# A change to a kernel

A Trainium2 kernel in Tile. Each change is traced through the code before it is run; then its result is given, and at the end why.

## The inputs

From the reference program:

~~~python
D_MODEL = 2048
BATCH = 1
SEQ = 256
DEPTH = 1
MIX_WIDTH = D_MODEL
HEAD_DIM = 128
ATTN_WIDTH = MIX_WIDTH // 2
ATTN_HEADS = ATTN_WIDTH // HEAD_DIM
POOL_WIDTH = MIX_WIDTH - ATTN_WIDTH
POOL_WINDOWS = (2, 4, 8, 16)
POOL_GROUPS = len(POOL_WINDOWS)
POOL_GROUP_WIDTH = POOL_WIDTH // POOL_GROUPS
IN_WIDTH = 3 * ATTN_WIDTH + POOL_WIDTH
MOBA_BLOCK = 256
MOBA_TOPK = 3
Q_CHUNK = 64
REL_BUCKETS = 32
REL_MAX_DIST = 1024
D_FF = 256 * ((8 * D_MODEL // 3 + 255) // 256)
CONV_WIDTH = 3
EPS = 1e-6
NEG = -1e30
kernel_name = 'hybrid_moba_pool_convffn'
_drawn_inputs = setup_inputs
def setup_inputs(seed: int = 0) -> dict:
    key = jax.random.key(seed)
    ks = jax.random.split(key, 16)
    f32 = jnp.float32
    nrm = lambda k, shape, s: jax.random.normal(k, shape, f32) * s
    return {
        'x': nrm(ks[0], (BATCH, SEQ, D_MODEL), 1.0),
        'attn_norm_g': 1.0 + nrm(ks[1], (DEPTH, D_MODEL), 0.02),
        'w_in': nrm(ks[2], (DEPTH, D_MODEL, IN_WIDTH), D_MODEL ** -0.5),
        'q_norm_g': 1.0 + nrm(ks[3], (DEPTH, HEAD_DIM), 0.02),
        'k_norm_g': 1.0 + nrm(ks[4], (DEPTH, HEAD_DIM), 0.02),
        'rel_bias': nrm(ks[5], (ATTN_HEADS, REL_BUCKETS), 0.5),
        'pool_w': nrm(ks[6], (DEPTH, POOL_GROUPS, POOL_GROUP_WIDTH, POOL_GROUP_WIDTH), POOL_GROUP_WIDTH ** -0.5),
        'pool_scale': 1.0 + nrm(ks[7], (DEPTH, POOL_WIDTH), 0.1),
        'w_out': nrm(ks[8], (DEPTH, MIX_WIDTH, D_MODEL), MIX_WIDTH ** -0.5),
        'ffn_norm_g': 1.0 + nrm(ks[9], (DEPTH, D_MODEL), 0.02),
        'w_up': nrm(ks[10], (DEPTH, D_MODEL, 2 * D_FF), D_MODEL ** -0.5),
        'conv_w': nrm(ks[11], (DEPTH, CONV_WIDTH, 2 * D_FF), CONV_WIDTH ** -0.5),
        'conv_b': nrm(ks[12], (DEPTH, 2 * D_FF), 0.01),
        'w_down': nrm(ks[13], (DEPTH, D_FF, D_MODEL), D_FF ** -0.5),
    }
def setup_inputs(seed=0):
    import zlib
    import numpy as np
    out = dict(_drawn_inputs(seed))
    spreads = {}
    factors = {'attn_norm_g': 4.403, 'q_norm_g': 8.0, 'k_norm_g': 8.0, 'ffn_norm_g': 4.177, 'conv_b': 8.0}
    for name, (base, spread) in spreads.items():
        noise = np.random.default_rng([zlib.crc32(name.encode()), seed]).standard_normal(out[name].shape)
        drawn = base * np.exp(spread * noise) if base else spread * noise
        out[name] = __import__('jax').numpy.asarray(drawn.astype(out[name].dtype))
    for name, factor in factors.items():
        out[name] = (out[name] * factor).astype(out[name].dtype)
    return out
~~~

## The kernel

This version passes the check below. Parts that the changes do not touch are left out, as marked.

~~~python
from contextlib import ExitStack
import numpy as np
import concourse.bass as bass
import concourse.tile as tile
from concourse import mybir
from concourse._compat import with_exitstack
F32 = mybir.dt.float32
F32R = mybir.dt.float32r
AF = mybir.ActivationFunctionType
OP = mybir.AluOpType
AX = mybir.AxisListType
P = 128
D = 2048
S = 256
NT = S // P
HD = 128
# ... lines 17 to 19 left out
NF = DFF // P
WINDOWS = (2, 4, 8, 16)
EPS = 1e-6
NEG = -1e30
L = 384
# ... lines 25 to 31 left out
C_FFN, C_PS, C_QG, C_KG, C_CW, C_CB = 0, 16, 24, 25, 26, 26 + 3 * 2 * NF
# ... lines 33 to 38 left out
STORED = ((0, 10, 0, 0, 0, 8), (0, 18, 0, 0, 2, 4), (0, 26, 0, 0, 4, 7), (0, 34, 0, 0, 6, 6), (0, 42, 0, 1, 0, 6), (0, 50, 0, 1, 2, 6), (1, 10, 1, 0, 0, 8), (1, 18, 1, 0, 2, 4), (1, 26, 1, 0, 4, 7), (1, 34, 1, 0, 6, 6), (1, 42, 1, 1, 0, 6), (1, 50, 1, 1, 2, 6), (2, 10, 2, 0, 0, 8), (2, 18, 2, 0, 2, 4), (2, 26, 2, 0, 4, 7), (2, 34, 2, 1, 1, 8))
HELD = (0, 4, 10)
KEPT = 12
HALVED = 2
TAIL = (10, 6)
SUMMED = {n: sorted(set(a + b)) for n, (a, b) in MIXED.items()}
OUT_MIXED = (1, 2, 4, 5)
OUT_SETS = {2: 1, 5: 1}
HEADS_MIXED = (3, 5, 6), (3, 4)
HEADS_SETS = {3: 1, 6: 1}, {3: 1, 4: 0}
HEADS_ORDER = range(0, KT, 2), (0, 2, 4, 6, 10, 8, 12, 14)
OUT_ORDER = (12, 14, 0, 2, 8, 4, 6, 10)
# ... lines 51 to 56 stand in the diff
        js = SUMMED[nq]
        wants = [("hid", 3 if g < len(js) and all(js[g] in m for m in MIXED[nq]) else 4)]
        wants += [("sx", 4)] if g < len(js) else []
        out.append([])
        for kind, n in wants:
            tag = next(t for t, (a, b) in free.items() if a + n <= b)
            out[-1].append((kind, tag, free[tag][0], n))
            free[tag][0] += n
    assert all(tag != "cl" or nq == 8 and g >= 6 for g, parts in enumerate(out) for _, tag, _, _ in parts), out
    return out
CELLS = {nq: cells(nq) for nq in MIXED}
def bucket(n):
# ... lines 69 to 74 left out
class Joined:
    def __init__(self, starts, *tiles):
        self.starts, self.tiles = starts, list(tiles)
    def __getitem__(self, i):
        ranged = isinstance(i[1], slice)
        t = sum((i[1].start if ranged else i[1]) >= k for k in self.starts) - 1
        d = self.starts[t]
        return self.tiles[t][(i[0], slice(i[1].start - d, i[1].stop - d) if ranged else i[1] - d) + tuple(i[2:])]
    def bitcast(self, dtype):
        return Joined(self.starts, *(t.bitcast(dtype) for t in self.tiles))
class Banks:
    def __init__(self, *tiles):
        self.tiles = tiles
# ... lines 88 to 90 left out
def layer(ctx: ExitStack, tc: tile.TileContext, xT, xtok, wts, par, rel_d, ident_d, icnt_d, out):
    nc = tc.nc
    ctx.enter_context(tc.manual_schedule())
    keep = ctx.enter_context(tc.tile_pool(name="keep", bufs=1))
    wpool = ctx.enter_context(tc.tile_pool(name="wpool", bufs=1))
    mm = ctx.enter_context(tc.tile_pool(name="mm", bufs=2, space=bass.MemoryType.PSUM))
    sm = ctx.enter_context(tc.tile_pool(name="sm", bufs=2, space=bass.MemoryType.PSUM))
    dram = ctx.enter_context(tc.tile_pool(name="dram", bufs=1, space=bass.MemoryType.DRAM))
    ectx = ExitStack()
    early = ectx.enter_context(tc.tile_pool(name="early", bufs=1))
    def acc(name):
        return mm.tile([P, 2, 512], F32, name=name, tag="acc")
    def aux(name):
        return mm.tile([P, 2, 512], F32, name=name, tag="aux", bufs=1)
    def small(name):
        return sm.tile([P, 512], F32, name=name, tag="small")
    def smalls(name):
        return Banks(small(name), small(name))
    pv = keep.tile([P, NPAR], F32, name="pv")
    def col(c):
        return pv[:, c:c + 1]
    raws, wparts, shift, late = {}, {}, {}, {}
    seven, stored = {}, {}
    def raw_tile():
        return wpool.tile([P, CH], F32, name="raw", tag="raw", bufs=RAWS)
    def load(c, pieces=1, j=0):
        if c not in raws:
            raws[c] = raw_tile()
        s = slice(j * CH // pieces, (j + 1) * CH // pieces)
# ... lines 120 to 134 left out
    held = {}
    def wpart(u, name):
        half = u % 2 ^ (u - u % 2 in seven)
        place = name, u // 2 % rings[name][0], half
        assert held.setdefault(place, u) == u or held[place] not in wparts
        held[place] = u
        return whole(u // 2, name)[:, half * HALF:(half + 1) * HALF]
    def raw(u):
        return raws[u // 2][:, (u % 2) * HALF:(u % 2 + 1) * HALF]
    def split_piece(u, lo, n, w=None):
# ... lines 145 to 147 left out
        w = raw(u)[:, lo:lo + n] if w is None else w
        nc.scalar.activation(wh, w, AF.Copy)
        nc.vector.tensor_tensor(wl, w, wh.bitcast(F32), op=OP.subtract)
    by_halves = {2}
    def raw_of(u):
        return raw(u - 1 if u - 1 in seven else u + 1 if u in seven else u)
    def split_high(u):
        wparts[u] = wpart(u, "wh"),
        nc.scalar.activation(wparts[u][0], raw_of(u), AF.Copy)
    def in_place(u):
        return u - u % 2 in seven and u // 2 not in stored
    def split_low(u):
        c = u // 2
        if in_place(u) or c in by_halves:
            nc.vector.tensor_tensor(wpart(u, "wl"), raw_of(u), wparts[u][0].bitcast(F32), op=OP.subtract)
# ... lines 163 to 166 left out
        else:
            nc.vector.tensor_tensor(whole(c, "wl"), raws[c], whole(c, "wh").bitcast(F32), op=OP.subtract)
# ... lines 169 to 178 left out
    def pair_sums(w, t13):
        nc.vector.tensor_tensor(t13, w[:, 512:1536], w[:, :1024], op=OP.subtract)
    def last_sums(w, t13):
        nc.vector.tensor_tensor(w[:, 1024:1536], w[:, 1024:1536], t13[:, :512], op=OP.subtract)
        nc.vector.tensor_tensor(w[:, 1536:], w[:, 1536:], w[:, 1024:1536], op=OP.subtract)
    def early_load(c):
        w = late["early"] = keep.tile([P, CH], F32, name="w", tag="cl")
        nc.sync.dma_start(w, wts[c])
    def early_sums():
        w = late["early"]
# ... lines 189 to 191 left out
    def early_store(c, part):
# ... lines 193 to 195 left out
        s = slice(0, HALF) if part == 0 else slice(HALF, 3 * HALF)
# ... lines 197 to 199 left out
    def both(parts, w, low=True):
        nc.scalar.activation(parts[0], w, AF.Copy)
        if low:
            nc.vector.tensor_tensor(parts[1], w, parts[0].bitcast(F32), op=OP.subtract)
    def only_low(parts, w):
        nc.vector.tensor_tensor(parts[1], w, parts[0].bitcast(F32), op=OP.subtract)
    def seven_high(u):
        if u // 2 in stored:
            return
        both(late["s"][seven[u]][1], raw(u + 1), low=False)
    def seven_low(u):
# ... lines 211 to 213 left out
        nc.vector.tensor_tensor(l, raw(u + 1), h.bitcast(F32), op=OP.subtract)
        release(u // 2)
    def release(c):
        raws.pop(c)
        next(loads, None)
    def tok_half(u, act, k0, ps, first, last):
        wh, wl = wparts.pop(u)
        for k in range(2):
            for n, (a, w) in enumerate(((0, wh), (1, wh), (0, wl))):
                for t in range(NT):
                    nc.tensor.matmul(ps[:, t, :], act[:, k0 + k, a, t * P:(t + 1) * P], w[:, k * 512:(k + 1) * 512],
                                     start=(first and k == 0 and n == 0), stop=(last and k == 1 and n == 2))
    def tok_tile(w, act, k, ps, first, last):
        for n, (a, i) in enumerate(((0, 0), (1, 0), (0, 1))):
            for t in range(NT):
                nc.tensor.matmul(ps[:, t, :], act[:, k, a, t * P:(t + 1) * P], w[i],
                                 start=(first and n == 0), stop=(last and n == 2))
    def feat_mm(ps, wh, wl, act, ks, first, last):
        for n, (ws, k) in enumerate(ks):
            nc.tensor.matmul(ps, wh[:, ws], act[:, k, :, :],
                             start=(first and n == 0), stop=False, skip_group_check=True)
            nc.tensor.matmul(ps[:, S:], wl[:, ws], act[:, k, 0, :], start=False,
                             stop=(last and n == len(ks) - 1), skip_group_check=True)
    def feat_sum(ps, wh, wl, act, ks, first, last):
        for n, (ws, k) in enumerate(ks):
            for i, (w, a) in enumerate(((wh, 0), (wh, 1), (wl, 0))):
                nc.tensor.matmul(ps, w[:, ws], act[:, k, a, :], start=(first and n == 0 and i == 0),
                                 stop=(last and n == len(ks) - 1 and i == 2))
    def feat_half(u, act, k0, ps, first, last):
        wh, wl = wparts.pop(u)
        for m in range(2):
            feat_mm(ps[:, m, :], wh, wl, act,
                    [(slice(k * 256 + m * P, k * 256 + (m + 1) * P), k0 + k) for k in range(4)],
# ... lines 247 to 253 left out
    def c_tiles(name, tail):
        return Joined((0, KEPT), c_head(name), c_tail(tail))
# ... lines 256 to 259 left out
    xsq = keep.tile([P, 2, 4 * S], F32, name="xsq", tag="cl"), early.tile([P, 2, 4 * S], F32, name="xsq", tag="s0")
    ident = keep.tile([P, P], F32, name="ident")
# ... lines 262 to 269 left out
    def load_xT(k0, k1):
        c = slice((k0 - 1) * S, (k1 - 1) * S) if k0 else slice(G0, W0 + 512)
        nc.sync.dma_start(xboth[:, c], xT[:, c])
    PAIRS = range(6, KT, 2)
    def x_high(k):
        nc.scalar.activation(xh[:, k, 0, :], xin(k), AF.Copy, scale=gain(k))
    def x_low(k):
        nc.vector.scalar_tensor_tensor(xh[:, k, 1, :], xin(k), gain(k),
                                       xh[:, k, 0, :].bitcast(F32), op0=OP.mult, op1=OP.subtract)
# ... lines 279 to 283 left out
    ps = small("ps_start")
# ... lines 285 to 297 left out
    nc.vector.tensor_scalar(xh[:, 0, 0, :], xin(0), gain(0), None, op0=OP.mult)
# ... lines 299 to 313 left out
    rel = early.tile([NH, 32], F32, name="rel")
    rsb = early.tile([NH, L], F32, name="rsb", tag="e", bufs=2)
    icnt = early.tile([P, 4, S], F32, name="icnt")
    band = dram.tile([NH, BAND, L], F32, name="band")
    def load_consts():
        nc.sync.dma_start(pv, par)
        nc.sync.dma_start(rel, rel_d)
        nc.sync.dma_start(ident, ident_d)
    def load_late():
        nc.sync.dma_start(icnt, icnt_d)
    def bias_rows():
        nc.gpsimd.memset(rsb, NEG)
        nc.gpsimd.tensor_copy(rsb[:, S - 16:S], rel[:, 16:])
        runs = {}
        for m in range(S - 16):
            runs.setdefault(bucket(S - 1 - m), []).append(m)
# ... lines 330 to 347 stand in the diff
    def mean_sq(dst, ps):
        nc.vector.tensor_scalar(dst, ps, 1.0 / D, EPS, op0=OP.mult, op1=OP.add)
    st = {}
    few = keep.tile([P, ROW - 16], F32, name="few")
    qs = few[:, :1]
    e1 = keep.tile([P, NT], F32, name="e1")
    r1 = keep.tile([P, NT], F32, name="r1")
    rrow = keep.tile([P, S], F32, name="rrow", tag="rrow")
    xsum = early.tile([P, S], F32, name="xsum")
    def squares(a, n0, n1):
        return xsq[a // 2][:, a % 2, n0:n1]
    def square(a):
        n = min(4 * S, G0 - 4 * a * S)
        nc.scalar.activation(squares(a, 0, n), xboth[:, 4 * a * S:4 * a * S + n], AF.Square)
        if n < 4 * S:
            nc.scalar.activation(squares(a, n, 4 * S), xin(0), AF.Square)
    def add_squares(a, b, n):
        nc.vector.tensor_tensor(squares(a, 0, n), squares(a, 0, n), b, op=OP.add)
    def stats1():
        ps = small("ps_row")
        nc.tensor.matmul(ps[:, :S], ones, xsum, start=True, stop=True)
        t = early.tile([P, S], F32, name="trow")
        mean_sq(t, ps[:, :S])
        t1 = early.tile([P, NT], F32, name="t1")
        d = early.tile([P, P], F32, name="diag")
        for h in range(NT):
            nc.vector.tensor_tensor_reduce(d, t[:, h * P:(h + 1) * P], ident, 1.0, 0.0, op0=OP.mult, op1=OP.add,
                                           accum_out=t1[:, h:h + 1])
        nc.vector.tensor_scalar(e1, t1, EPS, None, op0=OP.mult)
        rsqrt(r1, t1, NT, early, "n")
        nc.vector.tensor_scalar(qs, col(C_QG), HD ** -0.5, None, op0=OP.mult)
        st["trow"] = t
# ... lines 380 to 448 stand in the diff
        nc.gpsimd.memset(t_[:, :, :PAD], 0.0)
    def each(ps):
        return (0, 1) if isinstance(ps, Banks) else (slice(0, 2),)
    def halves_high(dst, ps):
        for m in each(ps):
            nc.scalar.activation(dst[:, m, :], ps[:, m, S:], AF.Copy)
    def halves_low(dst, ps):
        for m in each(ps):
            nc.vector.tensor_tensor(dst[:, m, :], ps[:, m, :S], dst[:, m, :], op=OP.add)
    def add_halves(dst, ps):
        halves_high(dst, ps)
        halves_low(dst, ps)
    def pool_window(ps, g):
        s = early.tile([P, 2, S], F32, name="pst", tag=("sq", "hn")[g % 2])
        eng = nc.gpsimd if g else nc.vector
        add_halves(s, ps)
        eng.tensor_tensor(pa[0][:, :, PAD:], s, rrow[:, None, :].to_broadcast([P, 2, S]), op=OP.mult)
        cur, d, i = pa[0], 1, 1
        while d < WINDOWS[g]:
            nxt = pa[i]
            eng.tensor_tensor(nxt[:, :, PAD:], cur[:, :, PAD:], cur[:, :, PAD - d:PAD + S - d], op=OP.add)
            cur, d, i = nxt, 2 * d, 3 - i
        eng.tensor_tensor(s, cur[:, :, PAD:], icnt[:, g:g + 1, :].to_broadcast([P, 2, S]), op=OP.mult)
        eng.tensor_tensor(s, s, pa[0][:, :, PAD:], op=OP.subtract)
        st["win", g] = s
    def pool_mixed(g):
        s = st.pop(("win", g))
        c = slice(8 + 2 * g, 10 + 2 * g)
        nc.scalar.activation(st["cat"][:, c, 0, :], s, AF.Copy)
        nc.vector.tensor_tensor(st["cat"][:, c, 1, :], s, st["cat"][:, c, 0, :].bitcast(F32), op=OP.subtract)
    def pool_half(u, g0):
        wh, wl = wparts.pop(u)
        cat = st["cat"]
        for i in range(2):
            g = g0 - i
            if g == 1:
                ps = [small("ps_pool")[:, :S] for m in range(2)]
            else:
                t = (aux if g == 2 else acc)("ps_pool")
                ps = [t[:, m, :S] for m in range(2)]
            for m in range(2):
                feat_sum(ps[m], wh, wl, cat,
                         [(slice((2 * i + k) * 256 + m * P, (2 * i + k) * 256 + (m + 1) * P), 8 + 2 * g + k)
                          for k in range(2)], True, True)
            st["pool", i] = ps
        for i in range(2):
            g, ps = g0 - i, st.pop(("pool", i))
            parts = [(8 + 2 * g + m, ps[m], col(C_PS + 2 * g + m)) for m in range(2)]
            for k, src, gc in parts:
                nc.scalar.activation(cat[:, k, 0, :], src, AF.Copy, scale=gc)
            for k, src, gc in parts:
                nc.vector.scalar_tensor_tensor(cat[:, k, 1, :], src, gc, cat[:, k, 0, :].bitcast(F32),
                                               op0=OP.mult, op1=OP.subtract)
# ... lines 502 to 504 left out
    def tok_block(act, ks, post, alloc=acc):
        box, runs = {}, []
        for i, k0 in enumerate(ks):
# ... lines 508 to 516 left out
    def v_blocks():
        box, runs = {}, []
        for i, tiles in enumerate(V_TILES):
            def run(u, i=i, tiles=tiles):
                if i == 0:
                    box["ps"] = [acc("ps_v") for b in range(2)][::-1]
                w = wparts.pop(u)
                for j, (k, b) in enumerate(tiles):
                    tok_tile([p[:, j * 512:(j + 1) * 512] for p in w], xh, k, box["ps"][b], k == 0, k == KT - 1)
# ... lines 526 to 529 left out
    def feat_block(act, post, alloc=acc):
        box, runs = {}, []
        for i, k0 in enumerate(XK):
# ... lines 533 to 541 left out
    def after(u, f):
        hooks.append((u, f))
# ... lines 544 to 549 left out
    def open_temps(down):
# ... lines 551 to 553 left out
        late["temps"] = late["ctx"].enter_context(tc.tile_pool(name="temps", bufs=1))
        if down:
            late["s"][1] = seven_tiles(late["temps"], 1)
    def open_heads():
        hs = keep.tile([P, 3 + len(HEADS_MIXED[0]), 1024], F32R, name="hs", tag="c")
        late["s"] = [seven_tiles(early, 0), [[hs[:, 0, :512], hs[:, 0, 512:]], [hs[:, 1, :], hs[:, 2, :]]]]
        late["sx"] = [hs[:, 3 + i, :].rearrange("p (n a t) -> p n a t", n=4, a=2)
                      for i in range(len(HEADS_MIXED[0]))]
    def open_late():
        ectx.close()
        pool = ctx.enter_context(tc.tile_pool(name="late", bufs=1))
        late["pool"] = pool
        late["x2"] = pool.tile([P, NT, D], F32, name="x2")
# ... lines 567 to 571 left out
        late["ss"] = few[:, 8:16].rearrange("p (t b) -> p t b", t=NT)
    def add_to_x2(ps, b, t, c=slice(0, 512)):
        x2 = late["x2"][:, t, b * 512:(b + 1) * 512][:, c]
        nc.vector.tensor_tensor(x2, ps[:, t, :][:, c], x2, op=OP.add)
        return x2
    def residual(ps, b):
        for t in range(NT):
            add_to_x2(ps, b, t)
            square_sum(b, t)
    def square_sum(b, t):
        sq = late["temps"].tile([P, 512], F32, name="xs", tag="y0")
        nc.scalar.activation(sq, late["x2"][:, t, b * 512:(b + 1) * 512], AF.Square,
                             accum_out=late["ss"][:, t, b:b + 1])
    def x2_T(b):
        if "h" not in late:
            late["h"] = k_tiles("x2h")
        x2, dst = late["x2"], late["h"]
        ps = (smalls if b else aux)("ps_x2T")
        for f in range(4):
            for t in range(NT):
                o = f * S + t * P
                nc.tensor.transpose(ps[:, o // 512, o % 512:o % 512 + P],
                                    x2[:, t, (4 * b + f) * P:(4 * b + f + 1) * P], ident)
        x2T = [ps[:, f // 2, f % 2 * S:(f % 2 + 1) * S] for f in range(4)]
        for f in range(4):
            k = 4 * b + f
            nc.scalar.activation(dst[:, k, 0, :], x2T[f], AF.Copy, scale=col(C_FFN + k))
        for f in range(4):
            k = 4 * b + f
            nc.vector.scalar_tensor_tensor(dst[:, k, 1, :], x2T[f], col(C_FFN + k),
                                           dst[:, k, 0, :].bitcast(F32), op0=OP.mult, op1=OP.subtract)
    def stats2():
        ms, r = few[:, 16:16 + NT], few[:, 20:20 + NT]
        nc.vector.tensor_reduce(ms, late["ss"], axis=AX.X, op=OP.add)
        mean_sq(ms, ms)
        rsqrt(r, ms, NT, None, "n2")
        late["dg"] = late["temps"].tile([P, NT, P], F32, name="dg", tag="fs", bufs=2)
        for t in range(NT):
            nc.vector.tensor_scalar(late["dg"][:, t, :], ident, r[:, t:t + 1], None, op0=OP.mult)
# ... lines 611 to 620 left out
    def row2():
        late["rrow"] = keep.tile([P, S], F32, name="rrow2", tag="rrow")
        ps = small("ps_row")
# ... lines 624 to 630 left out
    def conv(ps, f0_, which, then):
        pool = late["temps"]
        u = pool.tile([P, 2, S], F32, name="fs", tag="fs", bufs=2)
        cw = [[col(C_CW + i * 2 * NF + f0_ + m) for i in range(3)] for m in range(2)]
        made = []
        halves_high(u, ps)
        def scaled():
            halves_low(u, ps)
            nc.vector.tensor_tensor(u, u, late["rrow"][:, None, :].to_broadcast([P, 2, S]), op=OP.mult)
        def taps():
# ... lines 641 to 644 left out
            elif which:
                a = pool.tile([P, 2, S], F32, name="tap", tag="fs", bufs=2)
# ... lines 647 to 649 left out
            for m in range(2):
                nc.scalar.activation(y[:, m, :], u[:, m, :], AF.Identity, scale=cw[m][2], bias=col(C_CB + f0_ + m))
                nc.scalar.activation(a[:, m, :], u[:, m, :], AF.Copy, scale=cw[m][1])
            for m in range(2):
                nc.scalar.activation(u[:, m, :], u[:, m, :], AF.Copy, scale=cw[m][0])
            made.extend((y, a))
        def added():
            y = made[0]
            for d, a in enumerate((made[1], u), 1):
                nc.vector.tensor_tensor(y[:, :, d:], y[:, :, d:], a[:, :, :S - d], op=OP.add)
            then(y)
        later(1, scaled)
# ... lines 662 to 668 left out
    def value(ps, g, j):
# ... lines 670 to 679 left out
        def then(y):
            nc.vector.tensor_tensor(y, y, late["gate"], op=OP.mult)
# ... lines 682 to 684 left out
            later(1, lambda: nc.scalar.activation(hid[:, :, 0, :], cells, AF.Copy))
            later(2, lambda: nc.vector.tensor_tensor(hid[:, :, 1, :], cells, hid[:, :, 0, :].bitcast(F32),
                                                     op=OP.subtract))
# ... lines 688 to 691 left out
    def token_sums(y, s=None):
# ... lines 693 to 696 left out
        for n, (a, b, op) in enumerate(((a21, a22, OP.add), (s[:, 0, :], a11, OP.subtract), (a11, a21, OP.subtract),
                                        (a12, s[:, 1, :], OP.subtract))):
            eng.tensor_tensor(s[:, n, :], a, b, op=op)
    def sums_split(i, s=None, part=None):
        sx, s = late["sx"], late["sums"] if s is None else s
        if part != 1:
            nc.scalar.activation(sx[i][:, :, 0, :], s, AF.Copy)
        if part != 0:
            nc.vector.tensor_tensor(sx[i][:, :, 1, :], s, sx[i][:, :, 0, :].bitcast(F32), op=OP.subtract)
    def head_sums():
        hn, sq = early.tile([P, 2, 4, P], F32, name="s", tag="hn"), early.tile([P, 4, P], F32, name="s", tag="sq")
        late["heads"] = hn[:, 0], hn[:, 1], sq
        for j, s in zip(HEADS_MIXED[0], late["heads"]):
            for k in (2 * j, 2 * j + 1):
                nc.scalar.activation(xin(k), xin(k), AF.Copy, scale=gain(k))
            token_sums(xboth[:, (2 * j - 1) * S:(2 * j + 1) * S].rearrange("p (k n) -> p k n", n=S), s)
    def mixed_sums(k):
        cat = st["cat"].bitcast(F32)
        y = late["temps"].tile([P, 2, S], F32, name="fs", tag="fs", bufs=2)
        nc.vector.tensor_tensor(y, cat[:, k:k + 2, 0, :], cat[:, k:k + 2, 1, :], op=OP.add)
        token_sums(y)
    def triple(ps, act, w, first, last, skip=False):
        for n, (a, i) in enumerate(((0, 0), (1, 0), (0, 1))):
            nc.tensor.matmul(ps, act[a], w[i], start=(first and n == 0), stop=(last and n == 2), skip_group_check=skip)
    def down_pair(bp, nq, final, kind="down"):
        box, runs = {}, []
        mixed, sets, summed = MIXED[nq][bp], SETS[nq][bp], SUMMED[nq]
        order = ORDER[nq]
        mixer, heads = kind == "mixer", kind == "heads"
        if mixer:
            mixed, sets, summed, order = OUT_MIXED, OUT_SETS, OUT_MIXED, OUT_ORDER
        if heads:
# ... lines 729 to 733 left out
        def hid(j, h, t):
# ... lines 735 to 737 left out
            act = xh if heads else st["cat"]
            return [act[:, k + 1 - h, a, t * P:(t + 1) * P] for a in range(2)]
        def sums(i, n):
            return [late["sx"][i][:, n, a, :] for a in range(2)]
        def bank(t, b):
            return box["tok"][t][:, b, :]
        def part(w, c):
            return [p[:, 512 * c:512 * (c + 1)] for p in w]
        def banks():
            if heads and bp == 0:
                box["aux"] = acc("ps_p")
            box["tok"] = [(aux if heads and t == 0 else acc)("ps_down") for t in range(NT)]
            if heads and bp:
                st["ps"] = box["aux"] = acc("ps_p")
# ... lines 752 to 759 stand in the diff
            if h == 0:
                t13, (s1, s4) = wparts.pop(u + 1), late["s"][seven[u]]
                triple(box["p5"], sums(i, 0), part(t13, 0), first, last)
                triple(box["p7"], sums(i, 2), part(t13, 1), first, last)
                triple(box["aux"][:, 0, :], hid(j, 0, 0), s1, first, last)
                triple(box["aux"][:, 1, :], sums(i, 1), part(s4, 0), first, last)
            else:
                b2, s4 = wparts.pop(u - 1), late["s"][seven[u - 1]][1]
                triple(bank(0, 1), sums(i, 3), part(b2, 0), j == 0, False, end)
                triple(bank(0, 0), hid(j, 1, 0), part(b2, 1), j == 0, False, end)
                triple(bank(1, 0), hid(j, 1, 1), part(s4, 1), j == 0, False, end)
        def quad(u, j, h):
            w = wparts.pop(u)
# ... lines 773 to 776 left out
            passes = list(enumerate(((0, 0), (1, 0), (0, 1))))
            if heads and (fresh or closes):
                turns = [(p, t) for t in ((1, 0) if bp else (0, 1)) for p in passes]
            else:
                turns = [(p, t) for p in passes for t in range(NT)]
            for (n, (a, i)), t in turns:
                for b in range(2):
                    nc.tensor.matmul(bank(t, b), hid(j, h, t)[a], part(w, b if h == 0 else 1 - b)[i],
                                     start=(n == 0 and h == 0 and (fresh or j == normal and t == b == 1)),
                                     stop=(closes and n == 2),
                                     skip_group_check=end)
        def add_out(t, b, c, src):
            cols_ = slice((2 * bp + b) * 512 + c.start, (2 * bp + b) * 512 + c.stop)
            x2 = late["x2"][:, t, cols_]
            nc.vector.tensor_tensor(x2, src, x2, op=OP.add)
            return lambda: nc.sync.dma_start(out[:, t, cols_], x2)
        def last_quad(us, j):
            ws = [wparts.pop(u) for u in us]
            full = slice(0, 512)
            add_out(1, 1, full, bank(1, 1))
            ends = [small("ps_end")[:, :256] for _ in range(2)]
            pieces = [(t, b, full, bank(t, b), False) for t, b in ((0, 0), (0, 1), (1, 0))]
            pieces += [(1, 1, slice(256 * i, 256 * i + 256), ends[i], True) for i in range(2)]
            for t, b, c, ps, first in pieces:
                for h, w in enumerate(ws):
                    w = [p[:, c] for p in part(w, b if h == 0 else 1 - b)]
                    for n, (a, i) in enumerate(((0, 0), (1, 0), (0, 1))):
                        nc.tensor.matmul(ps, hid(j, h, t)[a], w[i], start=(first and h == 0 and n == 0),
                                         stop=(h == 1 and n == 2), skip_group_check=True)
# ... lines 806 to 809 left out
        def add_by_dma(dst, src):
            nc.gpsimd.dma_start(dst, src, accum_op=OP.add, max_dma_last_dim=HALF * 4)
        def add_part(n):
            x2 = late["x2"][:, :, 1024 * bp:1024 * (bp + 1)]
            pa_, p7 = box["aux"], box["p7"]
            if apart and n < 4:
                if n == 0:
                    box["st"] = keep.tile([P, 2, 1024], F32, name="st", tag="h")
                    s = box["st"][:, 0, :]
                    nc.scalar.activation(s[:, :512], pa_[:, 0, :], AF.Copy)
                    nc.vector.tensor_tensor(s[:, 512:], pa_[:, 1, :], s[:, :512], op=OP.add)
                    add_by_dma(x2[:, 0, :], s)
                elif n == 1:
                    s = box["st"][:, 1, :512]
                    nc.vector.tensor_tensor(s, p7, box["st"][:, 0, 512:], op=OP.add)
                    for b in range(2):
                        add_by_dma(x2[:, 1, 512 * b:512 * (b + 1)], s)
            elif n in (0, 2):
                if n and behind:
                    s = box["st"][:, 512:1024]
                else:
                    s = late["pool"].tile([P, 4, P], F32, name="s", tag="s").rearrange("p a n -> p (a n)")
                    nc.scalar.activation(s, p7 if n else pa_[:, 0, :], AF.Copy)
                nc.vector.tensor_tensor(pa_[:, 1, :], pa_[:, 1, :], s, op=OP.add)
            elif n == 1:
                nc.vector.tensor_tensor(x2[:, 0, :], pa_.rearrange("p a n -> p (a n)"), x2[:, 0, :], op=OP.add)
            elif n == 3:
                x = x2[:, 1, :].rearrange("p (b n) -> p b n", n=512)
                nc.vector.tensor_tensor(x, pa_[:, 1:2, :].to_broadcast([P, 2, 512]), x, op=OP.add)
            else:
                x, p5 = x2[:, :, 512:], box["st"][:, :512] if behind else box["p5"]
                nc.vector.tensor_tensor(x, p5[:, None, :].to_broadcast([P, 2, 512]), x, op=OP.add)
        def new_st():
            box["st"] = late["pool"].tile([P, 3072], F32, name="st", tag="s0")
        def save_parts():
            new_st()
            for i, p in enumerate((box["p5"], box["p7"])):
                nc.scalar.activation(box["st"][:, 512 * i:512 * i + 512], p, AF.Copy)
        def head_parts(n):
# ... lines 849 to 858 stand in the diff
            elif n == 1:
                k, q = box["raw"]
                nc.vector.tensor_tensor(q[:, 1, :], p5, k[:, 1, :], op=OP.add)
                nc.vector.tensor_tensor(q[:, 0, :], p5, q[:, 0, :], op=OP.add)
        def heads_end():
            for t in (1, 0) if bp else (0, 1):
                for b, raw_ in enumerate(box["raw"]):
                    nc.vector.tensor_tensor(raw_[:, t, :], bank(t, b), raw_[:, t, :], op=OP.add)
            st["k", bp], st["q", bp] = box["raw"]
        def close(u):
            if heads:
# ... lines 870 to 872 left out
            for t in range(NT):
                if mixer:
                    nc.vector.tensor_tensor(x2[:, t, :], box["tok"][t].rearrange("p b n -> p (b n)"), x2[:, t, :],
                                            op=OP.add)
                    continue
                if apart:
                    if t == 0:
                        box["st"] = keep.tile([P, 2, 1024], F32, name="st", tag="cl")
                    st_ = box["st"][:, t, :]
                else:
                    if t == 0 and not behind:
                        new_st()
                    st_ = box["st"][:, 1024 * (t + 1):1024 * (t + 2)]
                nc.scalar.activation(st_, box["tok"][t].rearrange("p b n -> p (b n)"), AF.Copy)
                add_by_dma(x2[:, t, :], st_)
            if apart:
                for t in range(NT):
# ... lines 890 to 893 left out
        apart = final and bp == 0
        behind = kind == "down" and bp == 1 and not final
        for j in range(nq):
            for h in range(2):
                at = 2 * j + h
                def run(u, j=j, h=h, at=at):
# ... lines 900 to 908 left out
                if behind and at == s_end + 1:
                    acts.append(save_parts)
                for i, n in enumerate(() if behind else range(2) if heads else (4, 0, 1) if apart else (4, 0, 1, 2, 3) if mixer else range(5)):
                    if at == s_end + 1 + (i * (rest - 1) // 5 if end else 0):
                        acts.append(lambda n=n: (head_parts if heads else add_part)(n))
                        run.adds = not end
                if at == 2 * nq - 1 and not end:
# ... lines 916 to 919 left out
        if behind:
            for n, u in enumerate((3, 4, 6, 6, 7)):
# ... lines 922 to 925 left out
    h0 = len(steps)
    after(12, open_heads)
    for i in range(len(HEADS_MIXED[0])):
        after(12 + i, lambda i=i: sums_split(i, late["heads"][i], 0))
        after(13 + i, lambda i=i: sums_split(i, late["heads"][i], 1))
    for b in range(2):
        steps += down_pair(b, 8, False, "heads")
    pool0 = len(steps)
    for g in (3, 2, 1, 0):
        steps += feat_block(lambda: xh, lambda ps, g=g: pool_window(ps, g))
        after(len(steps) + (2 if g else 0), lambda g=g: pool_mixed(g))
    assert AHEAD not in PAIRS
    for a, u in enumerate((2, 4, 7, 10)):
        after(u, lambda a=a: square(a))
    after(5, lambda: add_squares(0, squares(1, 0, 4 * S), 4 * S))
    after(8, lambda: add_squares(0, squares(2, 0, 4 * S), 4 * S))
    after(11, lambda: (add_squares(0, squares(3, 0, 4 * S), 4 * S), add_squares(0, squares(0, 2 * S, 4 * S), 2 * S),
                       nc.vector.tensor_tensor(xsum, squares(0, 0, S), squares(0, S, 2 * S), op=OP.add), head_sums()))
    after(10, load_consts)
    after(18, stats1)
# ... lines 946 to 969 stand in the diff
        if b == 0:
            steps.insert(o0 + 2, [lambda u: pool_half(u, 3)])
            steps.insert(o0 + 5, [lambda u: pool_half(u, 1)])
    after(o0 + 3, open_late)
    after(o0 + 11, lambda: x2_T(0))
    for i, j in enumerate(OUT_MIXED):
        after(o0 + 6 + 2 * i, lambda j=j: mixed_sums(OUT_ORDER[j]))
        after(o0 + 7 + 2 * i, lambda i=i: sums_split(i))
    after(len(steps) - 1, lambda: open_temps(True))
    steps += down_pair(1, 8, False, "mixer")
    f0 = len(steps)
# ... lines 981 to 983 left out
    after(f0 - 1, lambda: [square_sum(b, t) for t in range(NT) for b in (2, 3)])
# ... lines 985 to 990 left out
    for n, (g0, g1) in enumerate(THIRDS):
        nq = g1 - g0
        third.append((len(steps), nq))
        after(len(steps), lambda nq=g1 - g0: late.update(mixed=range(len(SUMMED[nq])), nq=nq))
        for g in range(g0, g1):
            one = feat_block(lambda: late["h"], lambda ps, g=g: gate(ps, g),
                             acc if g > g0 else smalls if n else aux)
            two = feat_block(lambda: late["h"], lambda ps, g=g, j=g - g0: value(ps, g, j))
            steps += one + two if g else [step for both in zip(one, two) for step in both]
# ... lines 1000 to 1008 left out
    for n, at, m, b, j, ahead in STORED:
        at += third[n][0]
        u0, nq = third[m]
        u = u0 + 8 * nq + b * 2 * nq + 2 * j
        after(at - 1, lambda: both(late["s"][0][0], late["early"][:, :512], low=False))
        after(at, early_sums)
        after(at + 2, lambda: last_sums(late["early"], late["t13"]))
        after(at + 3, lambda: both(late["s"][0][1], late["early"][:, 1024:], low=False))
        after(at + 4, lambda: only_low(late["s"][0][1], late["early"][:, 1024:]))
        after(at + 1, lambda c=u // 2: early_store(c, 0))
        after(at + 5, lambda c=u // 2: early_store(c, 1))
        after(u - ahead, lambda c=u // 2, i=SETS[nq][b].get(j, 0): load_set(c, i))
    for n, at, m, b, j, ahead in STORED:
        u0, nq = third[m]
        after(third[n][0] + at - 4, lambda c=(u0 + 8 * nq + b * 2 * nq + 2 * j) // 2: early_load(c))
# ... lines 1024 to 1031 left out
    def step(u):
# ... lines 1033 to 1035 left out
        for f in pending.pop(u, []) + acts:
# ... lines 1037 to 1063 left out
def chunks(w_in, pool_w, w_out, w_up, w_down):
# ... lines 1065 to 1068 left out
    def halves(w, c0, ks):
        both = []
        for k in ks:
            top, low = (w[i * P:(i + 1) * P, c0:c0 + 1024] for i in (k + 1, k))
            both += [top, np.concatenate([low[:, 512:], low[:, :512]], axis=1)]
        return both
    out = []
    for tiles in V_TILES:
        out.append(np.concatenate([w_in[k * P:(k + 1) * P, 2048 + 512 * b:2560 + 512 * b] for k, b in tiles], axis=1))
    for c0, ks in zip((0, 512), HEADS_ORDER):
        out += halves(np.concatenate([w_in[:, 1024 + c0:1536 + c0], w_in[:, c0:c0 + 512]], axis=1), 0, ks)
# ... lines 1080 to 1086 left out
    for g0, g1 in THIRDS:
        for g in range(g0, g1):
            one, two = feat(w_up, 256 * g), feat(w_up, DFF + 256 * g)
            out += one + two if g else [w for both in zip(one, two) for w in both]
        for c0 in range(0, D, 1024):
            out += halves(w_down, c0, [2 * (g0 + g) for g in ORDER[g1 - g0]])
    return np.stack([np.concatenate(out[i:i + 2], axis=1) for i in range(0, len(out), 2)])
def kernel(x, attn_norm_g, w_in, q_norm_g, k_norm_g, rel_bias, pool_w, pool_scale,
# ... lines 1095 to 1098 left out
    def cols(a):
        a = np.asarray(a)[0]
        return a.reshape(-1, P).T
    par = np.concatenate([cols(ffn_norm_g), cols(pool_scale), cols(q_norm_g),
                          cols(k_norm_g), cols(conv_w), cols(conv_b)], axis=1)
    icnt = np.zeros((P, 4, S), np.float32)
    for g, w in enumerate(WINDOWS):
        icnt[:, g, :] = np.float32(1.0) / np.minimum(np.arange(S) + 1, w).astype(np.float32)
    tokens = x.T.reshape(KT, P, S)
    arrays = {
        "xT": np.concatenate([*tokens[1:], cols(attn_norm_g), tokens[0], w_in[:P, 2048:2560]], axis=1),
        "xtok": x.reshape(NT, P, D).transpose(1, 0, 2),
# ... lines 1111 to 1113 left out
        "ident": np.eye(P, dtype=np.float32),
# ... lines 1115 to 1120 left out
    out = nc.dram_tensor("out", (P, NT, D), F32, kind="ExternalOutput").ap()
# ... lines 1122 to 1125 left out
~~~

## The check

Each version is built for the chip and then run in the instruction-level simulator with its race detector on. The run must end, and the outputs must be finite and agree with the reference within bounds. A version can fail by a data race, a semaphore race, a deadlock, NaN or inf, wrong values, a read of memory that it has not written, or a refusal by the build. The simulator fills memory that was never written with NaN and refuses most reads of bytes that still belong to an earlier tile. Tile gives a tile its slot at its first write; tiles of one tag take their slots in the order in which the code first writes them, while other ready work may be reordered; a deadlock over slots is found when the kernel is built. The race detector takes semaphore waits and drains, with what follows from them, as order. Queue order serves between TensorE's matmuls and transposes, except in the row-tile case below; on another engine it does not order a compute instruction's write after an earlier compute instruction's read, whatever the distance. It also counts as data races, when nothing orders them, two engines on one PSUM bank and 32-partition quadrant, reads included; two matmuls from different row tiles of one tiling mode into one bank and quadrant; and two Pool instructions in which different Q7 cores both read or both write the same 16 partitions, the cores being counted from each operand's start partition. A wait on an engine's compute instruction covers its earlier compute instructions. Most reads of SBUF or PSUM bytes last written under another tensor's name are refused, padding included.

## Change 1, to the kernel above

~~~diff
--- before.py
+++ after.py
@@ -51,6 +51,7 @@
 ORDER = {n: [js.index(j) if j in js else len(js) + j - sum(i < j for i in js) for j in range(n)]
          for n, js in SUMMED.items()}
 SUMS = 20
+NORM, HEAD = (0, 1, 2, 3), (1, 1, 2, 3, 3, 4, 5, 6, 7)
 def cells(nq):
     free, out = {"c": [0, 2 * KEPT], "sx": [0, SUMS], "cl": [0, 2 * (KT - KEPT)]}, []
     for g in range(nq):
@@ -330,18 +331,20 @@
         for b, ms in runs.items():
             nc.gpsimd.tensor_copy(rsb[:, ms[0]:ms[-1] + 1], rel[:, 31 - b:32 - b].to_broadcast([NH, len(ms)]))
         nc.gpsimd.dma_start(band, rsb[:, None, :].to_broadcast([NH, BAND, L]))
-    def bias_tile(h0):
-        t = early.tile([P, 4, S], F32, name="T", tag="T")
+    def bias_tile(b):
+        h0 = 4 * b
+        t = st["T", b] = st["place"] if b else early.tile([P, 4, S], F32, name="T", tag="T")
         for p0 in range(0, P, BAND):
             src = bass.AP(tensor=band.tensor, offset=band.offset + h0 * BAND * L + P - 1 - p0,
                           ap=[[L - 1, BAND], [BAND * L, 4], [1, S]])
             nc.gpsimd.dma_start(t[p0:p0 + BAND], src)
-        return t
     def rsqrt(dst, t, n, pool, tag):
         s = pool.tile([P, n], F32, name="rs_s", tag=tag + "_s") if pool else few[:, 24:24 + n]
         r = pool.tile([P, n], F32, name="rs_r", tag=tag + "_r") if pool else few[:, 28:28 + n]
         nc.scalar.activation(s, t, AF.Ln)
         nc.scalar.activation(r, s, AF.Exp, scale=-0.5)
+        newton(dst, s, r, t)
+    def newton(dst, s, r, t):
         nc.vector.tensor_tensor(s, r, r, op=OP.mult)
         nc.vector.scalar_tensor_tensor(s, s, -0.5, t, op0=OP.mult, op1=OP.mult)
         nc.vector.scalar_tensor_tensor(dst, s, 1.5, r, op0=OP.add, op1=OP.mult)
@@ -380,69 +383,93 @@
     v = early.tile([P, NT, NH * HD], F32, name="v")
     def v_evac(ps, b):
         nc.scalar.activation(v[:, :, b * 512:(b + 1) * 512], ps, AF.Copy)
-    def head_norm(ps):
-        sq = early.tile([P, NT * 4, HD], F32, name="sq", tag="sq")
-        psv = ps.rearrange("p t (h d) -> p (t h) d", d=HD)
-        nc.scalar.activation(sq, psv, AF.Square)
-        m = early.tile([P, NT * 4], F32, name="m", tag="m")
-        nc.vector.tensor_reduce(m, sq, axis=AX.X, op=OP.add)
-        for t in range(NT):
-            nc.vector.tensor_scalar(m[:, t * 4:t * 4 + 4], m[:, t * 4:t * 4 + 4], 1.0 / HD,
-                                    e1[:, t:t + 1], op0=OP.mult, op1=OP.add)
-        r = early.tile([P, NT * 4], F32, name="hr", tag="hr")
-        rsqrt(r, m, NT * 4, early, "h")
-        nc.vector.tensor_tensor(psv, psv, r[:, :, None].to_broadcast([P, NT * 4, HD]), op=OP.mult)
-        return psv
-    def head_T(n, gc, name, ps):
+    def head_norm(u, key):
+        box = {}
+        def view():
+            return st[key].rearrange("p t (h d) -> p (t h) d", d=HD)
+        def squared():
+            box["sq"] = early.tile([P, NT * 4, HD], F32, name="sq", tag="sq")
+            nc.scalar.activation(box["sq"], view(), AF.Square)
+        def means():
+            m = box["m"] = early.tile([P, NT * 4], F32, name="m", tag="m", bufs=2)
+            nc.vector.tensor_reduce(m, box["sq"], axis=AX.X, op=OP.add)
+            for t in range(NT):
+                nc.vector.tensor_scalar(m[:, t * 4:t * 4 + 4], m[:, t * 4:t * 4 + 4], 1.0 / HD,
+                                        e1[:, t:t + 1], op0=OP.mult, op1=OP.add)
+        def roots():
+            box["s"], box["r"] = (early.tile([P, NT * 4], F32, name=n, tag=n, bufs=2) for n in ("hs", "hr"))
+            nc.scalar.activation(box["s"], box["m"], AF.Ln)
+            nc.scalar.activation(box["r"], box["s"], AF.Exp, scale=-0.5)
+        def scaled():
+            s, r = box["s"], box["r"]
+            newton(r, s, r, box["m"])
+            nc.vector.tensor_tensor(view(), view(), r[:, :, None].to_broadcast([P, NT * 4, HD]), op=OP.mult)
+        for k, f in zip(NORM, (squared, means, roots, scaled)):
+            after(u + k, f)
+    def head_T(nm, b):
+        ps = acc("ps_T") if b else st["ps"]
+        n = st[nm, b].rearrange("p t (h d) -> p (t h) d", d=HD)
         for h in range(4):
             for t in range(NT):
                 o = h * S + t * P
                 nc.tensor.transpose(ps[:, o // 512, o % 512:o % 512 + P], n[:, t * 4 + h, :], ident)
-        dst = early.tile([P, 4, S], F32, name=name, tag=name)
-        nc.scalar.activation(dst, ps.rearrange("p a (h t) -> p (a h) t", t=S), AF.Copy, scale=gc)
-        return dst
-    hst = {}
+        st[nm + "ps", b] = ps
+    def head_T_out(nm, b):
+        dst = st[nm + "T", b] = early.tile([P, 4, S], F32, name=nm + "T", tag=nm + "T")
+        nc.scalar.activation(dst, st[nm + "ps", b].rearrange("p a (h t) -> p (a h) t", t=S), AF.Copy,
+                             scale=qs if nm == "q" else col(C_KG))
     HALVES = ((0, slice(0, P)), (1, slice(P, L)))
-    def scores(h, qT, kT, T):
-        j = h % 4
-        ps = small("ps_s")
-        for t, s in HALVES:
-            nc.tensor.matmul(ps[:, s], qT[:, j, t * P:(t + 1) * P], kT[:, j, :(t + 1) * P],
-                             start=(t == 0), stop=True, skip_group_check=True)
-        e = early.tile([P, L], F32, name="e", tag="e", bufs=2)
-        mx = early.tile([P, 4], F32, name="mx", tag="mx", bufs=2)
-        for t, s in HALVES:
-            nc.vector.tensor_tensor_reduce(e[:, s], ps[:, s], T[:, j, (1 - t) * P:], 1.0, NEG, op0=OP.add, op1=OP.max,
-                                           accum_out=mx[:, t:t + 1])
-        nc.vector.tensor_scalar(mx[:, :2], mx[:, :2], -1.0, None, op0=OP.mult)
-        for t, s in HALVES:
-            nc.scalar.activation(e[:, s], e[:, s], AF.Exp, bias=mx[:, t:t + 1], accum_out=mx[:, 2 + t:3 + t])
-        hst[h] = e, mx
-    def normalise(h):
-        e, mx = hst[h]
-        nc.vector.reciprocal(mx[:, 2:4], mx[:, 2:4])
-        for t, s in HALVES:
-            nc.scalar.activation(e[:, s], e[:, s], AF.Copy, scale=mx[:, 2 + t:3 + t])
-    def probs_T(h):
-        e = hst[h][0]
-        ps = small("ps_eT")
-        for b in range(3):
-            nc.tensor.transpose(ps[:, b * P:(b + 1) * P], e[:, b * P:(b + 1) * P], ident)
-        eT = early.tile([P, L], F32, name="eT", tag="eT", bufs=2)
-        for t, s in ((0, slice(0, S)), (1, slice(S, L))):
-            nc.scalar.activation(eT[:, s], ps[:, s], AF.Copy, scale=r1[:, t:t + 1])
-        hst[h] = eT
-    def head_out(h):
-        eT = hst.pop(h)
-        ps = aux("ps_av")[:, 0, :]
-        hs = slice(h * HD, (h + 1) * HD)
-        nc.tensor.matmul(ps[:, :S], v[:, 0, hs], eT[:, :S], start=True, stop=False, skip_group_check=True)
-        nc.tensor.matmul(ps[:, P:S], v[:, 1, hs], eT[:, S:L], start=False, stop=True, skip_group_check=True)
-        if "cat" not in st:
-            st["cat"] = c_tiles("cat", "cat")
-        cat = st["cat"]
-        nc.scalar.activation(cat[:, h, 0, :], ps[:, :S], AF.Copy)
-        nc.vector.tensor_tensor(cat[:, h, 1, :], ps[:, :S], cat[:, h, 0, :].bitcast(F32), op=OP.subtract)
+    def head(u, h):
+        b, j = h // 4, h % 4
+        box = {}
+        def scores():
+            ps = box["s"] = small("ps_s")
+            qT, kT = st["qT", b], st["kT", b]
+            for t, s in HALVES:
+                nc.tensor.matmul(ps[:, s], qT[:, j, t * P:(t + 1) * P], kT[:, j, :(t + 1) * P],
+                                 start=(t == 0), stop=True, skip_group_check=True)
+        def biased():
+            ps, T = box["s"], st["T", b]
+            e = box["e"] = early.tile([P, L], F32, name="e", tag="e", bufs=2)
+            mx = box["mx"] = early.tile([P, 4], F32, name="mx", tag="mx", bufs=2)
+            for t, s in HALVES:
+                nc.vector.tensor_tensor_reduce(e[:, s], ps[:, s], T[:, j, (1 - t) * P:], 1.0, NEG, op0=OP.add,
+                                               op1=OP.max, accum_out=mx[:, t:t + 1])
+            nc.vector.tensor_scalar(mx[:, :2], mx[:, :2], -1.0, None, op0=OP.mult)
+        def powers():
+            e, mx = box["e"], box["mx"]
+            for t, s in HALVES:
+                nc.scalar.activation(e[:, s], e[:, s], AF.Exp, bias=mx[:, t:t + 1], accum_out=mx[:, 2 + t:3 + t])
+        def normalise():
+            e, mx = box["e"], box["mx"]
+            nc.vector.reciprocal(mx[:, 2:4], mx[:, 2:4])
+            for t, s in HALVES:
+                nc.vector.tensor_scalar(e[:, s], e[:, s], mx[:, 2 + t:3 + t], None, op0=OP.mult)
+        def probs_T():
+            e = box["e"]
+            ps = box["eT"] = small("ps_eT")
+            for i in range(3):
+                nc.tensor.transpose(ps[:, i * P:(i + 1) * P], e[:, i * P:(i + 1) * P], ident)
+        def turned():
+            ps, eT = box["eT"], early.tile([P, L], F32, name="eT", tag="eT", bufs=2)
+            for t, s in ((0, slice(0, S)), (1, slice(S, L))):
+                nc.scalar.activation(eT[:, s], ps[:, s], AF.Copy, scale=r1[:, t:t + 1])
+            box["eT"] = eT
+        def mixed_values():
+            if h == 0:
+                st["av"] = aux("ps_av")
+            eT, ps, hs = box["eT"], st["av"][:, h % 2, :], slice(h * HD, (h + 1) * HD)
+            nc.tensor.matmul(ps[:, :S], v[:, 0, hs], eT[:, :S], start=True, stop=False, skip_group_check=True)
+            nc.tensor.matmul(ps[:, P:S], v[:, 1, hs], eT[:, S:L], start=False, stop=True, skip_group_check=True)
+        def high():
+            if "cat" not in st:
+                st["cat"] = c_tiles("cat", "cat")
+            nc.scalar.activation(st["cat"][:, h, 0, :], st["av"][:, h % 2, :S], AF.Copy)
+        def low():
+            nc.vector.tensor_tensor(st["cat"][:, h, 1, :], st["av"][:, h % 2, :S],
+                                    st["cat"][:, h, 0, :].bitcast(F32), op=OP.subtract)
+        for k, f in zip((0, *HEAD), (scores, biased, powers, normalise, probs_T, turned, mixed_values, high, low)):
+            after(u + k, f)
     PAD = 16
     pa = [early.tile([P, 2, PAD + S], F32, name=f"pa{i}") for i in range(3)]
     for t_ in pa:
@@ -752,8 +779,8 @@
         def quad_sums(u, j, h):
             first, last, i = j == mixed[0], j == mixed[-1], summed.index(j)
             if first and h == 0:
-                if "aux" not in box:
-                    box["aux"] = (acc if heads else aux)("ps_p")
+                if not heads:
+                    box["aux"] = aux("ps_p")
                 box["p5"], box["p7"] = small("ps_p5"), small("ps_p7")
             if j == 0 and h == 0:
                 banks()
@@ -849,10 +876,11 @@
             pa_, p5, p7 = box["aux"], box["p5"], box["p7"]
             if n == 0:
                 if bp:
-                    r = early.tile([P, 2, NT, 512], F32, name="kqraw", tag="s0")
-                    box["raw"] = k, q = r[:, 0], r[:, 1]
+                    r = early.tile([P, 3, NT, 512], F32, name="kqraw", tag="s0")
+                    box["raw"], st["place"] = (r[:, 0], r[:, 1]), r[:, 2].rearrange("p t (h n) -> p (t h) n", n=S)
                 else:
-                    box["raw"] = k, q = [early.tile([P, NT, 512], F32, name=t + "raw", tag=t + "T") for t in "kq"]
+                    box["raw"] = [early.tile([P, NT, 512], F32, name=t + "raw", tag=t + "T") for t in "kq"]
+                k, q = box["raw"]
                 nc.scalar.activation(k[:, 0, :], pa_[:, 0, :], AF.Copy)
                 nc.vector.tensor_tensor(q[:, 0, :], pa_[:, 1, :], k[:, 0, :], op=OP.add)
                 nc.vector.tensor_tensor(k[:, 1, :], p7, q[:, 0, :], op=OP.add)
@@ -946,24 +974,17 @@
     after(44, lambda: rsqrt(rrow, st["trow"], S, early, "w"))
     after(15, load_late)
     after(24, bias_rows)
-    after(28, lambda: st.__setitem__(("T", 0), bias_tile(0)))
-    def heads_T(nm, b):
-        st[nm + "T", b] = head_T(st[nm, b], qs if nm == "q" else col(C_KG), nm + "T", acc("ps_T") if b else st["ps"])
+    after(28, lambda: bias_tile(0))
+    e0 = h0 + 15
     for b in range(2):
-        e = h0 + 16 * b + 15
-        kT, qT, at, apart = ((11, 12, 13, 2), (3, 4, 5, 2))[b]
-        for nm, n in zip("kq", ((6, 8), (1, 2))[b]):
-            after(e + n, lambda nm=nm, b=b: st.__setitem__((nm, b), head_norm(st[nm, b])))
-        after(e + kT, lambda b=b: heads_T("k", b))
-        after(e + qT, lambda b=b: heads_T("q", b))
-        for j in range(4):
-            h, u = 4 * b + j, e + at + apart * j
-            after(u, lambda h=h, b=b: scores(h, st["qT", b], st["kT", b], st["T", b]))
-            after(u + 1, lambda h=h: normalise(h))
-            after(u + 3, lambda h=h: probs_T(h))
-            after(u + 5, lambda h=h: head_out(h))
-        if b == 0:
-            after(e + at + 3 * apart + 1, lambda: st.__setitem__(("T", 1), bias_tile(4)))
+        e = e0 + 16 * b
+        for nm, n, at in zip("kq", ((6, 8), (1, 2))[b], ((13, 14), (5, 6))[b]):
+            head_norm(e + n, (nm, b))
+            after(e + at, lambda nm=nm, b=b: head_T(nm, b))
+            after(e + at + 1, lambda nm=nm, b=b: head_T_out(nm, b))
+    for h, u in enumerate((15, 17, 19, 21, 23, 25, 27, 29)):
+        head(e0 + u, h)
+    after(e0 + 14, lambda: bias_tile(1))
     o0 = len(steps)
     for b in range(2):
         steps += tok_block(lambda: st["cat"], OK, lambda ps, b=b: residual(ps, b), smalls if b else acc)
~~~

### Trace

1. Hunks in order.
   - `NORM`, `HEAD`: new step offsets.
   - `bias_tile(b)`: T for heads 4–7 goes to `st["place"]` instead of tag "T".
   - `rsqrt` is split, with `newton` taken out.
   - `head_norm`, `head_T` and the per-head functions become staged hooks. Tags "m", "hs", "hr" have bufs 2; `st["av"]` is one "aux" PSUM tile for all eight heads; the probability scaling moves from ScalarE to VectorE.
   - `quad_sums`: `aux("ps_p")` only when not heads.
   - `head_parts`: kqraw (tag "s0") grows from 2 to 3 parts.
   - Hook registrations: new steps counted from `e0 = h0 + 15`.

2. Step numbers. Each heads `down_pair` has 2 × 8 = 16 steps, so `pool0 = h0 + 32 = e0 + 17`. `feat_half` takes four k tiles of 16, so a `feat_block` has 4 steps and four of them have 16. Hence `o0 = h0 + 48 = e0 + 33`. The old last `head_out` fell at h0+31+11+5 = h0+47 = o0−1.

3. Head stages. `zip((0, *HEAD), ...)` pairs 10 offsets with 9 functions: scores 0, biased 1, powers 1, normalise 2, probs_T 3, turned 3, mixed_values 4, high 5, low 6. The trailing 7 is dropped by `zip`, and every function still gets an offset. Head 0 runs e0+15..21, head 3 e0+21..27 and head 7 e0+29..35, so low of head 7 is at o0+2.

4. Does `st["ps"]` get overwritten early for b=0? k transposes at e0+13 and is copied out at e0+14; q's `head_T` is at e0+14, registered after k's `head_T_out`, and is copied out at e0+15, registered before scores of head 0. The tile's WAR is tracked in that order, so k and q do not mix.

5. b=1: k squared 17, means 18, roots 19, scaled 20, T 21, out 22; q is one step later, out 23. At e0+18, k's means are registered before q's squared, so the single "sq" slot passes on. kT of b=1 is written at 22, after scores of head 3 at 21; qT at 23, before scores of head 4 in the same step. `ps_T` for q takes an acc slot after k's copy-out was issued, or another free one. No cycle forms.

6. T of b=1: who writes it before biased of head 4 at e0+24? `after(e0 + 14, lambda: bias_tile(1))` fills `r[:, 2]`. `st["place"]` is set by `head_parts(0)` in the second pair, whose last mixed j is 4, so about at = 9 or 10, i.e. e0+10 or e0+11. The view `"p t (h n) -> p (t h) n"` gives [128, 4, 256], contiguous, and all BAND blocks are written. T of b=0 is a separate tile, so its late readers do not matter. Tag "s0" holds 3 × 1024 × 4 = 12288 bytes now; whether it grows depends on `seven_tiles`, which is left out, and the space total cannot be formed.

7. Small slots: order s0, s1, eT0, s2, eT1. eT0 (step 18) follows biased of head 0 (16); s2 (19) follows biased of head 1 (18). Tag "e" with bufs 2: e2 at 20, e0 last read at 18. mx and eT also hand over in time.

8. The new VectorE scaling is a `tensor_scalar` with a [P,1] fp32 operand, all in SBUF, which is legal. `reciprocal` before it writes that operand; Tile adds the wait.

9. `quad_sums` for heads: `banks()` sets `box["aux"]` for both bp at j = 0, before the first mixed j = 3. The removed branch is not needed.

10. `st["av"]`: bank h%2. Mixed of head h+2 is at u+8, low of h at u+6. The Trainium skill's PSUM page makes `first_mm` clear a whole bank for the written quadrants; alternate heads use separate banks, and low waits for high through cat. No mixing.

11. Who else takes "aux", with `bufs=1`? It is now held from e0+19 to the last read, low of head 7 at o0+2. Before, the last `head_out` freed it at o0−1. `steps.insert(o0 + 2, [lambda u: pool_half(u, 3)])` runs at that same step, and for g == 2 it does `(aux if g == 2 else acc)("ps_pool")`.

12. Which goes first in step o0+2, the step's body or its hook? Most of `step` is left out. A printed line helps: `after(f0 - 1, lambda: [square_sum(b, t) ...])` for b 2, 3 reads x2 columns that the mixer pair finishes in its last step, f0−1 (`if at == 2 * nq - 1 and not end:`). In a passing kernel that hook must follow the step's body. So hooks come after the body, as the name `after` says.

13. Follow it. The body of o0+2 issues matmuls for g=3 into acc, then for g=2 into aux, then ScalarE copies, then VectorE `scalar_tensor_tensor` reading the g=2 bank. Only after that does the hook issue low of head 7 on VectorE, which reads `st["av"]`. TensorE waits for `st["av"]` to be released by low(7); VectorE's earlier instruction waits for those matmuls; low(7) sits behind it. The Trainium skill's PSUM page gives VectorE a strict FIFO queue, so low(7) cannot pass. That is a cycle if code order is kept, which `tc.manual_schedule()` suggests.

14. Could it escape? If the scheduler let the ready low(7) go ahead of the blocked instruction, the slot would be freed. The printed lines do not show that manual scheduling does so.

15. Remaining: `open_late` at o0+3 closes `early`; the last read of eT is at o0, so that holds. The tok_block steps at o0 and o0+1 read cat in the order of `OK`, which is left out; head 7's high and low now come at o0+1 and o0+2.

16. Weighing: the one fault followed to an end is the aux slot at o0+2, met when the build allocates slots, ahead of any value. The forecast is a deadlock, with doubt left by the unseen `step` and by how manual scheduling orders ready work.

Verdict before the run: it deadlocks (chance of passing: 36 in 100).

### Result

The version deadlocked.

~~~text
DeadlockException: Deadlock detected!
Tile ps_pool_1746 (needed by I-1747, InstMatmult from kernel.py::241) is waiting for a slot of tag 'aux' of pool 'mm' (bufs=1); all of that tag's slots are held by ps_av_1209.
Tile raw_1795 (needed by I-1796, InstDMACopy from kernel.py::129) is waiting for a slot of tag 'raw' (without tag= or offset=, a tile's tag is its name) of pool 'wpool' (bufs=4); all of that tag's slots are held by raw_1570, raw_1633, raw_1694, raw_1731.
If the tiles on a line above must be live at the same time, raise bufs= for their tag or give some of them another tag.
  line 1143, in kernel: with tile.TileContext(nc) as tc:
~~~

## Trying a fix

Steps 11 to 13 found it: ps_av_1209 is `st["av"]`, the only aux slot, still due a read by `low` of head 7 at e0+35 = o0+2; ps_pool_1746 is the g == 2 tile in that step's body. The raw_1795 line likely follows.

~~~diff
--- before.py
+++ after.py
@@ -983,5 +983,5 @@
             after(e + at, lambda nm=nm, b=b: head_T(nm, b))
             after(e + at + 1, lambda nm=nm, b=b: head_T_out(nm, b))
-    for h, u in enumerate((15, 17, 19, 21, 23, 25, 27, 29)):
+    for h, u in enumerate((15, 17, 19, 21, 23, 24, 25, 26)):
         head(e0 + u, h)
     after(e0 + 14, lambda: bias_tile(1))
~~~

Head 7 now ends at e0+32 = o0-1, as before the change, so the aux slot is free before `pool_half` and the heads' part of cat is complete before o0. Heads 4 to 7 start one step apart: recounted in likely registration order, small, e, mx and eT each keep at most two live tiles, and low of head 4 precedes mixed values of head 6. No space is added. The hidden risk is a fault behind the deadlock. Chance of passing: 77 in 100.

The patched version passed the check.

The run confirms that the build now ends and the outputs agree with the reference; the patched version was not run on a chip. The fault is cured: the last read of the aux tile moves ahead of the next request, with no check loosened. Heads 5 to 7 give up their two-step spacing, and head 7 starts three steps earlier, where one would free the slot before o0+2. Left-out lines set the order of body and hooks, but the patch does not rest on it: `low` of head 7 now comes in step o0-1, three steps before the request. The printed `pool_half(u, 1)` takes no aux tile.

## Why change 1 failed

The deciding rule, from the message and the check's terms: a slot must be released by instructions that do not stand behind the one waiting for it. Before the change each `head_out` took its own aux tile, the last at o0−1, so the tag was free when `pool_half(u, 3)` asked for it.

On a chip. The build stops while the instructions are being ordered, so no program exists and nothing reaches a chip.

On a chip. The build stops while the instructions are being ordered, so no program exists and nothing reaches a chip.

The trace in hindsight. Steps 11 to 13 decided it and hold. The recount agrees: 29+6 = 35 and 48−15 = 33.

The first result settles the doubt of step 14: no ready `low` slipped ahead. It also bears out step 12, which inferred the order of body and hooks from another hook because most of `step` is left out.

Step 6 (the step at which `st["place"]` is set, and the space of "s0") and step 9 (where `banks()` is called for j = 0) rested partly on left-out lines. The patched version keeps both places unchanged and passes.

To carry over. When a change lengthens the life of a tile, compare its last use, in the order of issue, with the first write of the later tile that needs its slot. If that use stands behind an instruction that waits for the later tile, the slot is never freed.
